# Two-layer adaptive-norm mixer network over prompt tokens and short sequences

A Trainium2 kernel in raw Bass, and a series of changes to it. Each change is traced through the code, then its result is given.

One program per engine runs in a single block, and semaphores alone order the engines. Weights arrive by DMA in the two slots of `raw`; for each step `act` writes a first part into `w_hi`, `dve` writes the remainder into `w_lo`, and PE multiplies in two halves that `half_done` counts, into `ps` banks `2 * par` and `2 * par + 1`. `epilogue` on `act` and `dve` then drains those banks with activations, gating or residual additions, while the halves of the next step are split. A second weight stream passes through the two slots of `aring` and gives the adaptive scales and shifts, four slots to a unit. `mix0` and `mix1` hold the gated linear attention of layer 0 and the spatial gating and softmax attention of layer 1.

## The inputs

The reference program's inputs, by name, type and shape:

~~~text
x_prompt: float32 [1, 256, 2048]
x_sample: float32 [8, 4, 2048]
c_prompt: float32 [1, 2048]
c_sample: float32 [8, 2048]
state_conv: float32 [8, 30, 1024]
state_gla: float32 [8, 4, 128, 256]
cache_k: float32 [8, 128, 2, 64]
cache_v: float32 [8, 128, 2, 64]
w_ada: float32 [2, 2048, 12288]
b_ada: float32 [2, 12288]
g_mix: float32 [2, 2048]
g_ffn: float32 [2, 2048]
w_in_ab: float32 [2048, 5136]
conv_w: float32 [31, 1024]
conv_b: float32 [1024]
conv_ln_g: float32 [1024]
conv_ln_b: float32 [1024]
gla_w_gate: float32 [16, 512]
gla_b_gate: float32 [512]
gla_g_norm: float32 [256]
w_in_cd: float32 [2048, 3328]
sgu_w: float32 [4, 128, 128]
sgu_b: float32 [4, 128]
sgu_ln_g: float32 [1024]
sgu_ln_b: float32 [1024]
att_sinks: float32 [16]
w_out: float32 [2, 2048, 2048]
w_ffn_gate: float32 [2, 2048, 5632]
w_ffn_up: float32 [2, 2048, 5632]
w_ffn_down: float32 [2, 5632, 2048]
g_final: float32 [2048]
~~~

## The kernel

This version passes the check below. Parts that the changes do not touch are left out, as marked.

~~~python
from contextlib import ExitStack
import concourse.bass as bass
from concourse import mybir
import numpy as np
F32 = mybir.dt.float32
F32R = mybir.dt.float32r
U32 = mybir.dt.uint32
ALU = mybir.AluOpType
ACT = mybir.ActivationFunctionType
AX = mybir.AxisListType
P = 128
D = 2048
KT = D // P
NP_TOK = 256
NSEQ, TS = 8, 4
T = NP_TOK + NSEQ * TS
S9 = 1 + NSEQ
TAPS, HIST = 31, 30
UW = HIST + NP_TOK
SW = HIST + TS
UE = UW + NSEQ * SW
CT = 8
FF_T = 44
BLK = FF_T // 2
HEADS = 4
SLOT = 2 * KT * P
ADA_N = 512
UNITS = 6 * D // ADA_N
KEYS = P + NSEQ * TS
EPS = 1e-6
GELU_2C = 2.0 * (2.0 / np.pi) ** 0.5
GELU_K = GELU_2C * 0.044715
NEG = -1e30
SLOPES = [float(np.float32(2.0 ** (-8.0 * (h + 1) / 16))) for h in range(16)]
VEC = {}
_at = 0
for _name, _n in (("g_mix", 2 * KT), ("g_ffn", 2 * KT), ("g_final", KT), ("conv_b", CT), ("conv_ln_g", CT),
                  ("conv_ln_b", CT), ("gla_b_gate", HEADS), ("gla_g_norm", 2), ("sgu_ln_g", CT), ("sgu_ln_b", CT),
                  ("b_ada", 2 * 96), ("conv_w", CT * TAPS)):
    VEC[_name] = _at
    _at += _n
NVEC = _at
class Seg:
    def __init__(self, kind, layer, bodies, m, first, unit=None, group=0):
        self.kind, self.layer, self.bodies, self.m = kind, layer, bodies, m
        self.first = first
        self.unit = unit
        self.group = group
        self.steps = bodies * m
        self.ktiles = {"zr": 8, "down": BLK // 2}.get(kind, KT)
        self.two = kind not in ("zr", "down")
        self.width = 2 * self.ktiles * P
        self.act_links = {"gate": 4, "gu": 4, "sgu": 8}.get(kind, 0)
        self.dve_links = {"gate": 2 * TAPS - 1, "zconv": 2 * TAPS - 1, "gu": 2, "out": 4,
                          "down": 2 if group else 4}.get(kind, 0)
def plan():
    segs, norm = [], "norm"
    segs += [Seg("zr", 0, 1, 1, 0), Seg("gate", 0, 4, 2, 0, 8), Seg("zconv", 0, 4, 2, 8, 12, 0),
             Seg("z", 0, 2, 2, 16, 16, 16)]
    segs += ["mix0", Seg("out", 0, 4, 2, 0, 18), norm]
    for layer in range(2):
        if layer:
            segs += [Seg("kv", 1, 1, 1, 0), Seg("q", 1, 2, 2, 1), Seg("sgu", 1, 4, 2, 5), "mix1",
                     Seg("out", 1, 4, 2, 0), norm]
        segs += [Seg("gu", layer, 11, 2, 0, None if layer else 22),
                 Seg("down", layer, 8, 2, 0, None if layer else 33, 0)]
        if layer:
            segs += [Seg("gu", 1, 11, 2, 22)]
        else:
            segs += [Seg("gu", 0, 7, 2, 22, 41), Seg("gu", 0, 4, 2, 36)]
        segs += [Seg("down", layer, 8, 2, 16, None, 1), norm]
    return segs
PLAN = plan()
SEGS = [s for s in PLAN if isinstance(s, Seg)]
_n = _sig = _gel = _x = 0
_q = KT
for _s in SEGS:
    _s.n0, _s.sig0, _s.gel0, _s.q0, _s.x0 = _n, _sig, _gel, _q, _x
    _n += _s.steps
    if _s.kind in ("gate", "gu"):
        _sig += _s.steps
    if _s.kind == "sgu":
        _sig += 2 * _s.steps
        _gel += 2 * _s.steps
        _q += CT
    if _s.kind == "z":
        _q += CT
    if _s.kind == "out" or _s.kind == "down" and _s.group:
        _q += KT
        _x += KT
STEPS = _n
for _a, _b in zip(SEGS, SEGS[1:] + [None]):
    _a.next = _b
for _a, _b in zip(PLAN, PLAN[1:]):
    if isinstance(_a, Seg):
        _a.then_wait = not isinstance(_b, Seg) or "down" in (_a.kind, _b.kind)
SGU_SEG = next(s for s in SEGS if s.kind == "sgu")
Z_SEG = next(s for s in SEGS if s.kind == "z")
SQUARES = [0, 16, 24, 40, 56, 64, 80, 96]
NORM_STATS = [1, 3, 4, 6, 7]
GLA_A = 4 * 18
def lin(i, per, c):
    return c if i is None else i * per + c
class Links:
    def __init__(self, eng, sem):
        self.eng, self.sem, self.n, self.i, self.per = eng, sem, 0, None, 0
    def value(self, n):
        return n if self.i is None else self.i * self.per + n
    def mark(self, ins):
        ins.then_inc(self.sem, 1)
        self.n += 1
        return self.n
    def wait(self, n):
        self.eng.wait_ge(self.sem, self.value(n))
    def link(self, ins):
        self.wait(self.mark(ins))
    def enter(self, i, per):
        self.i, self.per, self.start = i, per, self.n
    def leave(self, turns):
        assert self.n - self.start == self.per, (self.n - self.start, self.per)
        self.n = self.start + turns * self.per
        self.i = None
def build(nc, t, o):
    ctx = ExitStack()
    with ctx:
        def sb(name, shape, dt=F32, stack=ctx):
            return stack.enter_context(nc.sbuf_tensor(name, shape, dt))
        sems = {}
        def sem(name):
            if name not in sems:
                sems[name] = ctx.enter_context(nc.semaphore(name))
            return sems[name]
# ... lines 133 to 206 left out
        ps = ctx.enter_context(nc.psum_tensor("ps", [P, 8, 512], F32))
        ADA_BANK, LA_BANK, SEL_BANK, MEAN_BANK, STAT_BANK, M_BANK = 4, 4, 5, 5, 6, 7
# ... lines 209 to 240 left out
        LAYER_STEPS = {"out": KT // 2, "gu": FF_T, "down": 2 * KT}
        def flat(ap):
            return ap.rearrange("p a n -> p (a n)")
        def at(buf, j, lo=0, hi=None):
            hi = buf.shape[-1] if hi is None else hi
            return flat(buf[:, bass.ds(j, 1), lo:hi])
        def seqs(ap):
            return ap.rearrange("p (b t) -> p b t", t=TS)
        def flat_at(buf, j):
            return buf[:, bass.ds(j, 1)]
        def rows_s(j):
            return at(uext, j, UW, UE).rearrange("p (b w) -> p b w", w=SW)
        def taps_s(j, k):
            return rows_s(j)[:, :, k:k + TS]
        y_all = uext[:, :, 0:NP_TOK]
        y_all_s = uext[:, :, UW:UE].rearrange("p c (b w) -> p c b w", w=SW)[:, :, :, 0:TS]
        def unit_uses(u):
            return lin(u[0], 4, 4 * u[1] + (HEADS if u[1] >= 18 else 0))
        def first_unit(u):
            return u[0] is None and u[1] == 0
        def unit_no(u):
            return lin(u[0], 1, u[1])
        def steps_of(seg, i, base):
            for j in range(seg.m):
                k = seg.m * base + j
                yield lin(i, seg.m, seg.n0 + k), (seg.n0 + k) % 2, lin(i, seg.m, k)
        block = ctx.enter_context(nc.Block())
        @block.sync
        def _(sp):
# ... lines 270 to 275 left out
            def load_ada(u, s):
                if not (first_unit(u) and s < 2):
                    sp.wait_ge(ada_used, unit_no(u) * 4 + (s - 1))
                rows = t["w_ada"][bass.ds(unit_no(u) * 4 + s, 1)]
                sp.dma_start(aring[:, s % 2, :], rows.rearrange("a p n -> p (a n)")) \
                    .then_inc(ada_landed[s % 2], 16)
# ... lines 282 to 290 left out
            def mix0():
# ... lines 292 to 295 left out
                for h in range(HEADS):
                    if h < 2:
                        sp.wait_ge(ada_used, GLA_A + h - 1)
                    else:
                        sp.wait_ge(state_stored, 16 * (h - 1))
# ... lines 301 to 325 left out
            sp.dma_start(vec[:], t["vec"]).then_inc(consts_landed, 16)
            sp.dma_start(ident[:], t["ident"]).then_inc(consts_landed, 16)
            for s in range(4):
                load_ada((None, 0), s)
# ... lines 330 to 368 left out
        def _(pool):
            L = Links(pool, pool_links)
# ... lines 371 to 374 left out
            def sum_squares(n, q):
                for k in range(n):
# ... lines 377 to 381 left out
                    else:
                        pool.wait_ge(sq_added, q + k)
                        pool.tensor_tensor(ssq[:], ssq[:], sqb[:, (q + k) % 2], ALU.add).then_inc(sq_added, 1)
            sum_squares(KT, 0)
            pool.wait_ge(act_ready, KT)
# ... lines 387 to 401 left out
        def _(pe):
# ... lines 403 to 421 left out
            def ada_slot(u, s):
# ... lines 423 to 425 left out
                for j in range(4):
                    mm = pe.matmul(ps[32 * j:32 * j + 32, ADA_BANK, :], cond[:, 4 * s + j, :],
                                   aring[:, s % 2, j * ADA_N:(j + 1) * ADA_N], start=(s == 0), stop=(s == 3))
                mm.then_inc(ada_used, 1)
            def ada_turn(u):
                pe.wait_ge(ada_rows, unit_no(u) + 1)
# ... lines 432 to 437 left out
            def stat():
                k = stats[0]
                pe.wait_ge(sq_added, SQUARES[k + 1])
                if k:
                    pe.wait_ge(rstd_ready, k)
                pe.matmul(ps[:, STAT_BANK, 0:T], ones[:], ssq[:], start=True, stop=True).then_inc(stat_ready, 1)
                stats[0] += 1
            def body(seg, i, base, first=False):
# ... lines 446 to 458 left out
            def mix0():
# ... lines 460 to 470 left out
                for h in range(HEADS):
# ... lines 472 to 488 left out
                    for c in range(2):
                        pe.transpose(ps[:, 6, c * P:(c + 1) * P], gkl[:, c * P:(c + 1) * P], ident[:])
                    pe.transpose(ps[0:32, 7, 0:P], gkl[:, NP_TOK:T], ident[:]).then_inc(kl_turned, 1)
                    pe.wait_ge(qk_ready, h + 1)
                    q, k = z[:, 2 * h, :], z[:, 2 * h + 1, :]
# ... lines 494 to 512 left out
                    for b in range(2):
                        vs = slice(b * P, (b + 1) * P)
                        for c in range(4):
                            if c % 2 == 0:
                                pe.matmul(ps[:, 2 + b, 64 * c:64 * c + P], vtok[:, c // 2, vs], att[:, c // 2, :],
                                          start=True, stop=False, skip_group_check=True)
                            if c:
                                pe.matmul(ps[:, 2 + b, 64 * c:64 * c + 64], gs[:, c - 1, vs], q[:, 64 * c:64 * c + 64],
                                          start=False, stop=True, skip_group_check=True)
                        pe.matmul(ps[:, 2 + b, NP_TOK:T], vtok_s[:, vs], att_s[:], start=True, stop=False)
                        for s in range(NSEQ):
                            cols = slice(NP_TOK + TS * s, NP_TOK + TS * s + TS)
                            mm = pe.matmul(ps[:, 2 + b, cols], aring[:, h % 2, 256 * s + b * P:256 * s + (b + 1) * P],
                                           q[:, cols], start=False, stop=(s == NSEQ - 1))
                    mm.then_inc(gla_yy, 1)
                    for r in range(2):
                        if r:
                            pe.wait_ge(snew_used, 2 * h + 1)
                        for s in range(4):
                            mm = pe.matmul(ps[:, s // 2, 256 * (s % 2):256 * (s % 2) + 256], klm[:, 4 * r + s, :],
                                           vtok_s[:], start=True, stop=True)
                        mm.then_inc(snew_ready, 1)
                        if r:
                            pe.wait_ge(osq_ready, h + 1)
                    for b in range(2):
                        mm = pe.matmul(ps[:, 4, 0:T], ones[:], sqb[:, b], start=(b == 0), stop=(b == 1))
                    mm.then_inc(ms_ready, 1)
                pe.wait_ge(snew_used, 2 * HEADS)
                pe.wait_ge(gla_y, HEADS)
                pe.wait_ge(gla_rs, HEADS)
            def mix1():
                pe.wait_ge(drained, SGU_SEG.n0 + SGU_SEG.steps)
                for j in range(CT):
                    mm = pe.matmul(ps[:, MEAN_BANK, 0:T], ones[:], zv[:, j, :], start=(j == 0), stop=(j == CT - 1))
                mm.then_inc(mean_ready, 1)
                stat()
                pe.wait_ge(mix1_consts, 16 * 6)
                pe.wait_ge(wsp_ready, 2)
                pe.wait_ge(mean_used, 2)
                pe.wait_ge(rstd_ready, stats[0])
                for g in range(4):
                    pe.wait_ge(v_ln, 2 * g + 2)
                    if g:
                        pe.wait_ge(vmix_ready, g)
                    for b in range(2):
                        for c in range(2):
                            pe.transpose(ps[:, 5, (2 * c + b) * P:(2 * c + b + 1) * P], zv[:, 2 * g + b, c * P:(c + 1) * P], ident[:])
                        mm = pe.transpose(ps[0:32, 6, b * P:(b + 1) * P], zv[:, 2 * g + b, NP_TOK:T], ident[:])
                    mm.then_inc(vmix_turned, 1)
                    pe.wait_ge(vmix_ready, g + 1)
                    for b in range(2):
# ... lines 564 to 566 left out
                        vs = slice(b * P, (b + 1) * P)
                        pe.matmul(bank, ones[0:1, :], bsp[0:1, g, :], start=True, stop=False)
                        for c in range(2):
                            pe.matmul(bank[:, c * P:(c + 1) * P], vmix[:, c, vs], wsp[:, g, :], start=False, stop=False)
                        pe.matmul(bank[:, NP_TOK:T], vmix_s[:, vs], wsp_s[:, g, :], start=False, stop=True) \
                            .then_inc(mixed_ready, 1)
                pe.wait_ge(vmix_ready, 4)
                for c in range(2):
                    pe.transpose(ps[:, 5, c * P:(c + 1) * P], zkv[:, 1, c * P:(c + 1) * P], ident[:])
                pe.transpose(ps[0:32, 5, 256:384], zkv[:, 1, NP_TOK:T], ident[:]).then_inc(vtok1_turned, 1)
                for blk in range(2):
                    k0 = 0 if blk else P
                    for h in range(16):
                        g, r = h // 8, h % 8
                        gp = slice(64 * g, 64 * g + 64)
                        if 16 * blk + h >= 4:
                            pe.wait_ge(scored, 16 * blk + h - 3)
                        elif h < 2:
                            pe.wait_ge(sgu_mixed, CT)
                        if blk and h == 2:
                            pe.wait_ge(yd_ready, 1)
                        pe.matmul(ps[:, h % 4, k0:256], zq[gp, r, blk * P:(blk + 1) * P],
                                  zkv[gp, 0, blk * P - P + k0:(blk + 1) * P], start=True, stop=True).then_inc(scores_ready, 1)
                    pe.wait_ge(vtok1_ready, 1)
                    for h in range(16):
                        g, r = h // 8, h % 8
                        turn = 16 * blk + h
                        pe.wait_ge(probs_ready, turn + 1)
                        if turn >= 2:
                            pe.wait_ge(pt_ready, turn - 1)
                        for kb in range(1 - blk, 2):
                            mm = pe.transpose(ps[:, 6 + turn % 2, kb * P:(kb + 1) * P], sc[:, h, kb * P:(kb + 1) * P], ident[:])
                        mm.then_inc(pt_turned, 1)
                        pe.wait_ge(pt_ready, turn + 1)
                        if h == 0:
                            pe.wait_ge(scored, 16 * blk + 16)
                        for kb in range(1 - blk, 2):
                            mm = pe.matmul(ps[64 * g:64 * g + 64, 2 + r // 4, (r % 4) * P:(r % 4 + 1) * P],
                                           vtok1[:, blk - 1 + kb, 64 * g:64 * g + 64], ptp[:, turn % 2, kb * P:(kb + 1) * P],
                                           start=(kb == 1 - blk), stop=(kb == 1))
                        mm.then_inc(pv_done, 1)
                pe.wait_ge(kv_landed, 32)
                pe.wait_ge(qs_ready, 1)
                pe.wait_ge(yd_ready, 2)
                for s in range(NSEQ):
                    for g in range(2):
                        gp = slice(64 * g, 64 * g + 64)
                        out = ps[32 * (s % 4):32 * (s % 4) + 32, 2 * (s // 4) + g, 0:KEYS]
                        rows = qs[gp, s].rearrange("p r t -> p (r t)")
                        pe.matmul(out[:, 0:P], rows, kcache[gp, s, :], start=True, stop=True)
                        mm = pe.matmul(out[:, P:KEYS], rows, zkv[gp, 0, NP_TOK:T], start=True, stop=True)
                mm.then_inc(scores_s_ready, 1)
                pe.wait_ge(probs_s_ready, 1)
                for c in range(4):
                    pe.transpose(ps[:, 4, c * P:(c + 1) * P], sc[:, c, 0:P], ident[:])
                for c in range(4):
                    mm = pe.transpose(ps[0:32, 5, c * P:(c + 1) * P], sc[:, c, P:KEYS], ident[:])
                mm.then_inc(pts_turned, 1)
                pe.wait_ge(pts_ready, 1)
                for s in range(NSEQ):
                    for g in range(2):
                        c = 2 * (s // 4) + g
                        out = ps[64 * g:64 * g + 64, 0, 32 * s:32 * s + 32]
                        cols = slice(c * P + 32 * (s % 4), c * P + 32 * (s % 4) + 32)
                        pe.matmul(out, vcache[:, s, 64 * g:64 * g + 64], ptp[:, 0, cols], start=True, stop=False)
                        mm = pe.matmul(out, vnew[:, 64 * g:64 * g + 64], ptp[0:32, 1, cols], start=False, stop=True)
                mm.then_inc(os_ready, 1)
                pe.wait_ge(act_ready, KT * (sets[0] + 1))
# ... lines 635 to 667 left out
        def _(act):
            L = Links(act, act_links)
            sums = [0]
            def split(seg, n, par, h):
                act.wait_ge(weights_landed[par], (n - par) * 8 + 16)
                if not (isinstance(n, int) and n == 0):
                    act.wait_ge(half_done, n * 2 + (h - 1))
                w = seg.width // 2
                act.activation(w_hi[:, h, 0:w], raw[:, par, h * w:(h + 1) * w], ACT.Copy).then_inc(hi_done, 1)
            def log_terms(out, in_, scale=1.0, bias=0.0):
                L.link(act.activation(out, in_, ACT.Abs, scale=scale, bias=bias))
                L.link(act.activation(out, out, ACT.Exp, scale=-1.0))
                return act.activation(out, out, ACT.Ln, bias=one[0:out.shape[0], :])
            def make_rstd(n, bank=STAT_BANK):
                L.link(act.activation(rstd[:], ps[:, bank, 0:T], ACT.Ln, scale=1.0 / n, bias=eps[:]))
                return act.activation(rstd[:], rstd[:], ACT.Exp, scale=-0.5)
            def stat_rstd(n):
                sums[0] += 1
                act.wait_ge(stat_ready, sums[0])
                make_rstd(n).then_inc(rstd_ready, 1)
            def wait_square(q):
                if not (isinstance(q, int) and q < 2):
                    act.wait_ge(sq_added, q - 1)
            def epilogue(seg, n, par, ls):
                b0, b1 = ps[:, 2 * par, 0:T], ps[:, 2 * par + 1, 0:T]
                act.wait_ge(half_done, n * 2 + 2)
                if seg.kind != "zr":
                    act.wait_ge(drained, n)
                if seg.kind == "zr":
                    act.activation(zr[:], ps[0:16, 2 * par, 0:T], ACT.Copy).then_inc(drained, 1)
                elif seg.kind in ("zconv", "z"):
                    act.activation(at(z, ls * 2 + seg.group), b0, ACT.Copy)
                    act.activation(at(z, ls * 2 + (seg.group + 1)), b1, ACT.Copy).then_inc(drained, 1)
                elif seg.kind == "kv":
                    act.activation(zkv[:, 0, :], b0, ACT.Copy)
                    act.activation(zkv[:, 1, :], b1, ACT.Copy).then_inc(drained, 1)
                elif seg.kind == "q":
                    act.activation(at(zq, ls * 2), b0, ACT.Copy, scale=0.125)
                    act.activation(at(zq, ls * 2 + 1), b1, ACT.Copy, scale=0.125).then_inc(drained, 1)
                elif seg.kind in ("gate", "gu"):
                    k = ls + seg.sig0
                    log_terms(sg[:, 0], b1 if seg.kind == "gate" else b0).then_inc(sig_terms, 1)
                    act.wait_ge(sig_log, k + 1)
                    act.activation(sg[:, 0], sg[:, 0], ACT.Exp).then_inc(sig_ready, 1)
                    if seg.kind == "gu":
                        act.wait_ge(drained, n + 1)
                        act.activation(at(hid_hi, ls + seg.first % BLK), prod[:], ACT.Copy).then_inc(hid_hi_done, 1)
                elif seg.kind == "sgu":
                    for b, bank in enumerate((b0, b1)):
                        act.activation(sqb[:, b], bank, ACT.Square, scale=GELU_K ** 0.5).then_inc(gelu_sq, 1)
                    for b in range(2):
                        act.wait_ge(gelu_arg, ls * 2 + (seg.gel0 + b + 1))
                        log_terms(sg[:, b], sqb[:, b]).then_inc(sig_terms, 1)
                    for b in range(2):
                        act.wait_ge(sig_log, ls * 2 + (seg.sig0 + b + 1))
                        act.activation(sg[:, b], sg[:, b], ACT.Exp).then_inc(sig_ready, 1)
                elif seg.kind == "out" or seg.group:
                    for b in range(2 if seg.two else 1):
                        j = ls * 2 + b if seg.two else ls
                        act.wait_ge(x_updated, j + (seg.x0 + 1))
                        q = j + seg.q0
                        wait_square(q)
                        act.activation(sqb[:, b if seg.two else (seg.q0 + par + seg.n0) % 2], at(x, j), ACT.Square).then_inc(sq_ready, 1)
            def ada_copy(u):
                act.wait_ge(ada_used, unit_no(u) * 4 + 4)
                if not first_unit(u):
                    act.wait_ge(ada_cols, unit_no(u))
                act.activation(adarow[:], ps[:, ADA_BANK, :], ACT.Copy).then_inc(ada_rows, 1)
            def body(seg, i, base, last=False):
                for j, (n, par, ls) in enumerate(steps_of(seg, i, base)):
                    end = last and j == seg.m - 1
                    nxt = seg.next if end else seg
                    hurry = end and seg.then_wait
                    if nxt:
                        split(nxt, n + 1, 1 - par, 0)
                    if seg.unit is not None and j == 1:
                        ada_copy((i, seg.unit + base))
                    if nxt and not hurry:
                        split(nxt, n + 1, 1 - par, 1)
                    epilogue(seg, n, par, ls)
                    if nxt and hurry:
                        split(nxt, n + 1, 1 - par, 1)
            def norm(k, final=False):
                stat_rstd(D)
                layer, part = divmod(k, 2)
                shift = layer * 96 + part * 48
                for g in range(4):
                    act.wait_ge(tn_ready, 4 * k + g + 1)
                    for b in range(4):
                        j = 4 * g + b
                        if final:
                            ins = act.activation(tn[:, g % 2, b, :], tn[:, g % 2, b, :], ACT.Copy,
                                                 scale=vec[:, VEC["g_final"] + j:VEC["g_final"] + j + 1])
                        else:
                            ins = act.activation(tn[:, g % 2, b, 0:NP_TOK], tn[:, g % 2, b, 0:NP_TOK], ACT.Identity,
                                                 scale=amod[:, j, 0:1], bias=mods[:, shift + j, 0:1])
                    if final:
                        ins.then_inc(y_ready, 1)
                        continue
                    L.link(ins)
                    act.wait_ge(tn_samples, 4 * k + g + 1)
                    act.activation(act_hi[:, 4 * g:4 * g + 4, :], tn[:, g % 2], ACT.Copy).then_inc(nhi_done, 1)
            def mix0():
# ... lines 771 to 795 left out
                for h in range(HEADS):
# ... lines 797 to 813 left out
                    act.activation(sg[:], sg[:], ACT.Exp).then_inc(gsig_ready, 1)
                    act.wait_ge(gla_yy, h + 1)
                    act.activation(sqb[:], ps[:, 2:4, 0:T], ACT.Square).then_inc(osq_ready, 1)
                    act.wait_ge(ms_ready, h + 1)
# ... lines 818 to 820 left out
            def mix1():
# ... lines 822 to 842 left out
                act.activation(act_hi[:, 0:CT, :], zu[:], ACT.Copy).then_inc(mixhi_done, 1)
                for blk in range(2):
                    k0 = 0 if blk else P
                    act.wait_ge(row_max, blk + 1)
                    act.activation(small[:, 2, :], small[:, 2, :], ACT.Exp).then_inc(sink_exp, 1)
                    for h in range(16):
                        act.activation(sc[:, h, k0:256], sc[:, h, k0:256], ACT.Exp, bias=small[:, 1, h:h + 1],
                                       accum_out=small[:, 3, h:h + 1]).then_inc(exps, 1)
                    for h in range(16):
                        turn = 16 * blk + h
                        act.wait_ge(pt_turned, turn + 1)
                        if turn >= 2:
                            act.wait_ge(pv_done, turn - 1)
                        act.activation(ptp[:, turn % 2, k0:256], ps[:, 6 + turn % 2, k0:256], ACT.Copy).then_inc(pt_ready, 1)
                act.wait_ge(row_max, 3)
                act.activation(small[:, 2, 0:4], small[:, 2, 0:4], ACT.Exp).then_inc(sink_exp, 1)
                for c in range(4):
                    act.activation(sc[:, c, 0:KEYS], sc[:, c, 0:KEYS], ACT.Exp, bias=small[:, 1, c:c + 1],
                                   accum_out=small[:, 3, c:c + 1]).then_inc(exps, 1)
                act.wait_ge(pts_turned, 1)
                act.wait_ge(pv_done, 32)
                act.activation(ptp[:, 0, :], ps[:, 4, :], ACT.Copy)
                act.activation(ptp[0:32, 1, :], ps[0:32, 5, :], ACT.Copy).then_inc(pts_ready, 1)
                act.wait_ge(yd_ready, 3)
                act.activation(act_hi[:, CT:KT, :], zq[:], ACT.Copy).then_inc(mixhi_done, 1)
            act.preload_act_table_set("natural_log_exp_and_others")
            act.wait_ge(ones_set, 4)
            act.wait_ge(cond_landed, 16)
            cols = sg[:, 0, 0:KT * S9].rearrange("p (k s) -> p k s", s=S9)
            log_terms(cols, cond[:, :, 0:S9]).then_inc(cond_terms, 1)
            act.wait_ge(cond_log, 1)
            act.activation(cols, cols, ACT.Exp).then_inc(cond_sig, 1)
            act.wait_ge(x_landed, 16)
            for j in range(KT):
                wait_square(j)
                act.activation(sqb[:, j % 2], x[:, j, :], ACT.Square).then_inc(sq_ready, 1)
            act.wait_ge(cond_ready, 1)
            ada_copy((None, 0))
            with act.Fori(0, 7) as i:
                ada_copy((i, 1))
            split(SEGS[0], 0, 0, 0)
            split(SEGS[0], 0, 0, 1)
            norms = 0
            for seg in ["norm"] + PLAN:
                if seg == "norm":
                    norm(norms, final=norms == 4)
# ... lines 889 to 893 left out
                else:
                    if seg.bodies == 2:
                        body(seg, None, 0)
                    elif seg.bodies > 2:
                        with act.Fori(0, seg.bodies - 1) as i:
                            L.enter(i, seg.act_links)
                            body(seg, i, 0)
# ... lines 901 to 903 left out
        def _(dve):
            L = Links(dve, dve_links)
            def split_lo(seg, n, par, h):
                dve.wait_ge(hi_done, n * 2 + (h + 1))
                w = seg.width // 2
                dve.tensor_tensor(w_lo[:, h, 0:w], raw[:, par, h * w:(h + 1) * w], w_hi[:, h, 0:w].bitcast(F32),
                                  ALU.subtract).then_inc(split_done, 1)
# ... lines 911 to 930 left out
            def epilogue(seg, n, par, ls):
                if seg.kind in ("zr", "zconv", "z", "kv", "q"):
                    return
                b0, b1 = ps[:, 2 * par, 0:T], ps[:, 2 * par + 1, 0:T]
                dve.wait_ge(half_done, n * 2 + 2)
                dve.wait_ge(drained, n)
                if seg.kind in ("gate", "gu"):
                    k = ls + seg.sig0
                    s, gate_bank = sg[:, 0], b1 if seg.kind == "gate" else b0
                    dve.wait_ge(sig_terms, k + 1)
                    dve.scalar_tensor_tensor(s, gate_bank, 0.0, s, ALU.min, ALU.subtract).then_inc(sig_log, 1)
                    dve.wait_ge(sig_ready, k + 1)
                    if seg.kind == "gate":
                        dve.tensor_tensor(at(uext, ls, HIST, UW), b0[:, 0:NP_TOK], s[:, 0:NP_TOK], ALU.mult)
                        dve.tensor_tensor(rows_s(ls)[:, :, HIST:SW], seqs(b0[:, NP_TOK:T]), seqs(s[:, NP_TOK:T]),
                                          ALU.mult).then_inc(drained, 1)
                    else:
                        hid = ls + (seg.sig0 - CT - (2 * CT if seg.layer else 0))
                        if not (isinstance(hid, int) and hid == 0):
                            dve.wait_ge(hid_ready, hid)
                        L.link(dve.tensor_tensor(prod[:], b0, s, ALU.mult))
                        dve.tensor_tensor(prod[:], prod[:], b1, ALU.mult).then_inc(drained, 1)
                        j = ls + seg.first % BLK
                        dve.wait_ge(hid_hi_done, hid + 1)
                        dve.tensor_tensor(at(hid_lo, j), prod[:], at(hid_hi, j).bitcast(F32), ALU.subtract) \
                            .then_inc(hid_ready, 1)
                elif seg.kind == "sgu":
                    for b, bank in enumerate((b0, b1)):
                        dve.wait_ge(gelu_sq, ls * 2 + (seg.gel0 + b + 1))
                        dve.scalar_tensor_tensor(sqb[:, b], sqb[:, b], GELU_2C, bank, ALU.add, ALU.mult) \
                            .then_inc(gelu_arg, 1)
                    for b in range(2):
                        dve.wait_ge(sig_terms, ls * 2 + (seg.sig0 + b + 1))
                        dve.scalar_tensor_tensor(sg[:, b], sqb[:, b], 0.0, sg[:, b], ALU.min, ALU.subtract) \
                            .then_inc(sig_log, 1)
                    for b, (bank, out) in enumerate(((b0, zu), (b1, zv))):
                        dve.wait_ge(sig_ready, ls * 2 + (seg.sig0 + b + 1))
                        ins = dve.tensor_tensor(at(out, ls), bank, sg[:, b], ALU.mult)
                    ins.then_inc(drained, 1)
                elif seg.kind == "out":
                    resid(seg, b0, ls * 2, 0, None, x_updated)
                    resid(seg, b1, ls * 2 + 1, 1, drained, x_updated)
                else:
                    resid(seg, b0, ls, 0, drained, x_updated if seg.group else None)
            def conv(j, taps, marks):
                w = VEC["conv_w"]
                if 0 in taps:
                    if not (isinstance(j, int) and j == 0):
                        dve.wait_ge(conv_ready, j)
                    if L.n:
                        L.wait(L.n)
                for k in taps:
                    wk = flat_at(vec, j * TAPS + (w + k))
                    for s in range(2):
# ... lines 985 to 989 left out
                        if k == 0:
                            ins = dve.tensor_scalar(out, row, wk, flat_at(vec, j + VEC["conv_b"]), ALU.mult, ALU.add)
                        else:
                            ins = dve.scalar_tensor_tensor(out, row, wk, acc, ALU.mult, ALU.add)
                        if k == TAPS - 1 and s:
                            ins.then_inc(conv_ready, 1)
                        else:
                            marks[s] = L.mark(ins)
            def ada_bias(u):
                dve.wait_ge(ada_cols, unit_no(u) + 1)
                b = bass.ds(unit_no(u) * 4 + VEC["b_ada"], 4)
                dve.tensor_tensor(mods[:, bass.ds(unit_no(u) * 4, 4), :],
                                  ps[:, SEL_BANK, 0:64].rearrange("p (q s) -> p q s", s=16)[:, :, 0:S9],
                                  vec[:, b].unsqueeze(2).to_broadcast([P, 4, S9]), ALU.add).then_inc(ada_biased, 1)
            def body(seg, i, base, last=False):
                marks = [0, 0]
                for j, (n, par, ls) in enumerate(steps_of(seg, i, base)):
                    end = last and j == seg.m - 1
                    nxt = seg.next if end else seg
                    hurry = end and seg.then_wait
                    if nxt:
                        split_lo(nxt, n + 1, 1 - par, 0)
                        if not hurry:
                            split_lo(nxt, n + 1, 1 - par, 1)
                    epilogue(seg, n, par, ls)
                    if nxt and hurry:
                        split_lo(nxt, n + 1, 1 - par, 1)
                    if seg.unit is not None and j == 1:
                        ada_bias((i, seg.unit + base))
                    if seg.kind in ("gate", "zconv"):
                        tile = lin(i, 1, base + (4 if seg.kind == "zconv" else 0))
                        dve.wait_ge(drained, n + 1)
                        conv(tile, range(0, 16) if j == 0 else range(16, TAPS), marks)
            def norm(k, final=False):
                layer, part = divmod(k, 2)
                if not final:
                    scale = layer * 96 + part * 48 + KT
                    g = VEC["g_ffn" if part else "g_mix"] + KT * layer
                    L.link(dve.scalar_tensor_tensor(amod[:], mods[:, scale:scale + KT, :], 1.0,
                                                    vec[:, g:g + KT].unsqueeze(2).to_broadcast([P, KT, S9]),
                                                    ALU.add, ALU.mult))
                shift = layer * 96 + part * 48
                base = KT * [0, 2, 3, 5, 6][k]
                if base:
                    dve.wait_ge(act_ready, base)
                dve.wait_ge(rstd_ready, NORM_STATS[k])
                def scaled(g):
                    if final and g >= 2:
                        dve.wait_ge(y_stored[g % 2], 16)
                    elif g >= 2:
                        dve.wait_ge(act_ready, base + 4 * (g - 1))
                    dve.tensor_tensor(tn[:, g % 2], x[:, 4 * g:4 * g + 4, :],
                                      rstd[:].unsqueeze(1).to_broadcast([P, 4, T]), ALU.mult).then_inc(tn_ready, 1)
                def samples(g):
                    dve.wait_ge(tn_ready, 4 * k + g + 1)
                    cols = tn[:, g % 2, :, NP_TOK:T].rearrange("p k (b t) -> p k b t", t=TS)
                    js = slice(4 * g, 4 * g + 4)
                    L.link(dve.tensor_tensor(cols, cols, amod[:, js, 1:S9].unsqueeze(3).to_broadcast([P, 4, NSEQ, TS]), ALU.mult))
                    dve.tensor_tensor(cols, cols, mods[:, shift + 4 * g:shift + 4 * g + 4, 1:S9].unsqueeze(3)
                                      .to_broadcast([P, 4, NSEQ, TS]), ALU.add).then_inc(tn_samples, 1)
                def lo(g):
                    dve.wait_ge(nhi_done, 4 * k + g + 1)
                    js = slice(4 * g, 4 * g + 4)
                    dve.tensor_tensor(act_lo[:, js, :], tn[:, g % 2], act_hi[:, js, :].bitcast(F32), ALU.subtract) \
                        .then_inc(act_ready, 4)
                for g in range(4):
                    scaled(g)
                    if not final:
                        samples(g)
                        if g:
                            lo(g - 1)
                if not final:
                    lo(3)
# ... lines 1063 to 1075 left out
            def mix0():
# ... lines 1077 to 1096 left out
                for h in range(HEADS):
# ... lines 1098 to 1135 left out
                    dve.scalar_tensor_tensor(sg[:], z[:, 16 + 2 * h:18 + 2 * h, :], 0.0, sg[:], ALU.min, ALU.subtract) \
                        .then_inc(gsig_log, 1)
                    dve.wait_ge(gla_yy, h + 1)
                    for r in range(2):
                        dve.wait_ge(snew_ready, 2 * h + r + 1)
# ... lines 1141 to 1166 left out
            def denominators(n):
                L.link(dve.tensor_tensor(small[:, 4, 0:n], small[:, 3, 0:n], small[:, 2, 0:n], ALU.add))
                L.link(dve.reciprocal(small[:, 5, 0:n], small[:, 4, 0:n]))
            def mix1():
# ... lines 1171 to 1182 left out
                for blk in range(2):
                    k0 = 0 if blk else P
                    for h in range(16):
                        dve.wait_ge(scores_ready, 16 * blk + h + 1)
                        if blk:
                            dve.wait_ge(pt_turned, h + 1)
                        dve.scalar_tensor_tensor(sc[:, h, k0:256], dist[:, k0:256], SLOPES[h], ps[:, h % 4, k0:256],
                                                 ALU.mult, ALU.add).then_inc(scored, 1)
                    dve.wait_ge(scored, 16 * blk + 16)
                    attend(sc[:, :, k0:256], 16, sinks[:, 0:16])
                    dve.wait_ge(exps, 16 * blk + 16)
                    dve.wait_ge(sink_exp, blk + 1)
                    denominators(16)
                    for h in range(16):
                        dve.tensor_scalar(sc[:, h, k0:256], sc[:, h, k0:256], small[:, 5, h:h + 1], None, ALU.mult) \
                            .then_inc(probs_ready, 1)
                    dve.wait_ge(pv_done, 16 * blk + 16)
                    dve.wait_ge(qs_ready, 1)
                    dve.tensor_copy(zq[:, :, blk * P:(blk + 1) * P],
                                    ps[:, 2:4, :].rearrange("p a (r n) -> p (a r) n", n=P)).then_inc(yd_ready, 1)
                dve.wait_ge(scores_s_ready, 1)
                L.link(dve.tensor_tensor(sc[:, 0:4, 0:KEYS], ps[:, 0:4, 0:KEYS], bias_s[:], ALU.add))
# ... lines 1205 to 1211 left out
                for s in range(NSEQ):
                    ins = dve.tensor_copy(zq[:, :, NP_TOK + TS * s:NP_TOK + TS * (s + 1)],
                                          ps[:, 0, 32 * s:32 * s + 32].rearrange("p (r t) -> p r t", t=TS))
                ins.then_inc(yd_ready, 1)
                dve.wait_ge(mixhi_done, CT + HEADS + 2)
                dve.tensor_tensor(act_lo[:, CT:KT, :], zq[:], act_hi[:, CT:KT, :].bitcast(F32), ALU.subtract).then_inc(act_ready, CT)
# ... lines 1218 to 1251 left out
def tiles(w):
    k, n = w.shape
    return w.reshape(k // P, P, n // P, P).transpose(2, 1, 0, 3).reshape(n // P, P, k)
def paired(a, b):
    return np.concatenate([a, b], axis=2)
def columns(v):
    return v.reshape(-1, P).T
def kernel(**inputs):
# ... lines 1260 to 1289 left out
    f["sgu_wsT"] = np.tile(a["sgu_w"][:, :TS, :TS].transpose(2, 0, 1), (NSEQ, 1, NSEQ))
    f["sgu_bT"] = np.concatenate([a["sgu_b"], a["sgu_b"], np.tile(a["sgu_b"][:, :TS], (1, NSEQ))], axis=1)[None]
    sinks_p = np.broadcast_to(a["att_sinks"], (P, 16))
    sinks_s = np.tile(np.repeat(a["att_sinks"].reshape(2, 8), TS, axis=1).T, (4, 2))
    f["sinks"] = np.concatenate([sinks_p, sinks_s], axis=1)
    f["ident"] = np.eye(P)
    f["sel"] = np.tile(np.eye(32, S9), (4, 1))
# ... lines 1297 to 1299 left out
    f["causal64"] = np.tile((s_ <= q_)[:, None], (2, 2, 1)).astype(np.uint32)
# ... lines 1301 to 1321 left out
    for name, v in f.items():
        v = np.ascontiguousarray(v, dtype=v.dtype if v.dtype == np.uint32 else np.float32)
        arrays[f"in_{name}"] = v
        t[name] = nc.dram_tensor(f"in_{name}", v.shape, mybir.dt.from_np(v.dtype), kind="ExternalInput").ap()
    for name, shape in outs.items():
        o[name] = nc.dram_tensor(f"out_{name}", shape, F32, kind="ExternalOutput").ap()
# ... lines 1328 to 1342 left out
~~~

## The check

Each version is built for the chip and then run in the instruction-level simulator with its race detector on. The run must end, and the outputs must be finite and agree with the reference within bounds. A version can fail by a data race (a PSUM bank conflict among them), a semaphore race, a deadlock, NaN or inf, wrong values, a read of memory that it has not written, or a refusal by the build. The simulator fills memory that was never written with NaN and refuses most reads of bytes that still belong to an earlier tile.

## Change 1, to the kernel above

~~~diff
--- before.py
+++ after.py
@@ -91,9 +91,6 @@
 STEPS = _n
 for _a, _b in zip(SEGS, SEGS[1:] + [None]):
     _a.next = _b
-for _a, _b in zip(PLAN, PLAN[1:]):
-    if isinstance(_a, Seg):
-        _a.then_wait = not isinstance(_b, Seg) or "down" in (_a.kind, _b.kind)
 SGU_SEG = next(s for s in SEGS if s.kind == "sgu")
 Z_SEG = next(s for s in SEGS if s.kind == "z")
 SQUARES = [0, 16, 24, 40, 56, 64, 80, 96]
@@ -737,15 +734,12 @@
                 for j, (n, par, ls) in enumerate(steps_of(seg, i, base)):
                     end = last and j == seg.m - 1
                     nxt = seg.next if end else seg
-                    hurry = end and seg.then_wait
                     if nxt:
                         split(nxt, n + 1, 1 - par, 0)
                     if seg.unit is not None and j == 1:
                         ada_copy((i, seg.unit + base))
-                    if nxt and not hurry:
-                        split(nxt, n + 1, 1 - par, 1)
                     epilogue(seg, n, par, ls)
-                    if nxt and hurry:
+                    if nxt:
                         split(nxt, n + 1, 1 - par, 1)
             def norm(k, final=False):
                 stat_rstd(D)
@@ -1006,13 +1000,10 @@
                 for j, (n, par, ls) in enumerate(steps_of(seg, i, base)):
                     end = last and j == seg.m - 1
                     nxt = seg.next if end else seg
-                    hurry = end and seg.then_wait
                     if nxt:
                         split_lo(nxt, n + 1, 1 - par, 0)
-                        if not hurry:
-                            split_lo(nxt, n + 1, 1 - par, 1)
                     epilogue(seg, n, par, ls)
-                    if nxt and hurry:
+                    if nxt:
                         split_lo(nxt, n + 1, 1 - par, 1)
                     if seg.unit is not None and j == 1:
                         ada_bias((i, seg.unit + base))
~~~

The change drops `then_wait` and makes `body` on both `act` and `dve` always issue the second half's `split` and `split_lo` after `epilogue`. Two things are to be checked: whether every wait inside `epilogue` for step `n` can be met before half 1 of step `n + 1` is split, and whether `w_hi` and `w_lo` are overwritten only after the matmuls counted by `half_done` have read them.

`epilogue` for step n, on each engine where the kind has work, waits for `half_done` at 2n + 2, which PE reaches with the two halves of step n. Its further waits for `gate` and `gu` pass between the two engines: `act` raises `sig_terms`, `dve` answers with `sig_log`, `act` with `sig_ready`, and then `drained` and `hid_hi_done` follow. The printed waits of the other kinds are met by the two `epilogue` calls themselves or, for `sq_added`, by `pool`. Between `act` and `dve`, half 1 of step n + 1 is awaited through `hi_done` at 2n + 4 in `split_lo`. That call now stands behind `epilogue` on `dve`, as the matching `split` does on `act`, so neither engine needs half 1 while the exchange is open.

`split` for half 1 of step n + 1 waits for `half_done` at 2(n + 1) + 0 = 2n + 2, so `w_hi[:, 1]` is rewritten after step n's half 1. `split_lo` has no such wait, but its `hi_done` count is the increment of that very `split`, so `w_lo[:, 1]` inherits the order. Halves are still split in the order 0, 1, so every count names the same half.

Verdict: it passes the check.

Result: the version passed the check.

## Change 2, to the kernel above

~~~diff
--- before.py
+++ after.py
@@ -1006,13 +1006,10 @@
                 for j, (n, par, ls) in enumerate(steps_of(seg, i, base)):
                     end = last and j == seg.m - 1
                     nxt = seg.next if end else seg
-                    hurry = end and seg.then_wait
                     if nxt:
                         split_lo(nxt, n + 1, 1 - par, 0)
-                        if not hurry:
-                            split_lo(nxt, n + 1, 1 - par, 1)
                     epilogue(seg, n, par, ls)
-                    if nxt and hurry:
+                    if nxt:
                         split_lo(nxt, n + 1, 1 - par, 1)
                     if seg.unit is not None and j == 1:
                         ada_bias((i, seg.unit + base))
~~~

The change makes `body` on `dve` always issue the second `split_lo` after `epilogue`, while `body` on `act` keeps choosing its order by `hurry`. Two things are to be checked: whether the differing orders on the two engines leave no circular wait through `hi_done`, `split_done`, `half_done` and `drained`, and whether `w_hi[:, 1]` and `raw` stay unchanged until the later `split_lo` has read them.

On `act`, an ordinary step issues `split` for halves 0 and 1 of step n + 1 and then `epilogue` of step n. Half 1 waits for `half_done` at 2n + 2, and PE's half 1 of step n takes the `w_lo[:, 1]` that `split_lo` of step n made. `dve` issues that call behind its `epilogue` of step n - 1, whose partner on `act` stands a whole step earlier. Of the `split_lo` calls for step n + 1, `epilogue` of step n on `dve` then follows the half 0 call alone, which needs `hi_done` at 2n + 3, already issued. Each wait points to earlier work, so no circle closes. Where `hurry` holds, both engines run `epilogue` first.

The next writer of `w_hi[:, 1]` is the `split` of step n + 2, behind `half_done` at 2n + 4. Those matmuls consume the `w_lo[:, 1]` that the later `split_lo` writes. For `raw`, each `split_lo` carries its own `split_done` increment, and the calls keep their order, half 0 then half 1. A given count therefore still stands for the same completed reads.

Verdict: it passes the check.

Result: the version passed the check.

## Change 3, on top of change 1

This one passes the check and is taken as given; later changes start from it.

~~~diff
--- before.py
+++ after.py
@@ -859,7 +859,6 @@
                 act.activation(ptp[0:32, 1, :], ps[0:32, 5, :], ACT.Copy).then_inc(pts_ready, 1)
                 act.wait_ge(yd_ready, 3)
                 act.activation(act_hi[:, CT:KT, :], zq[:], ACT.Copy).then_inc(mixhi_done, 1)
-            act.preload_act_table_set("natural_log_exp_and_others")
             act.wait_ge(ones_set, 4)
             act.wait_ge(cond_landed, 16)
             cols = sg[:, 0, 0:KT * S9].rearrange("p (k s) -> p k s", s=S9)
~~~

## Change 4, on top of change 3

~~~diff
--- before.py
+++ after.py
@@ -534,6 +534,9 @@
                     for b in range(2):
                         mm = pe.matmul(ps[:, 4, 0:T], ones[:], sqb[:, b], start=(b == 0), stop=(b == 1))
                     mm.then_inc(ms_ready, 1)
+                    pe.wait_ge(gla_yy, h + 1)
+                    pe.matmul(ps[0:32, 7, 300:332], ident[:, 0:32], ident[:, 0:32], start=True, stop=True) \
+                        .then_inc(ada_used, 1)
                 pe.wait_ge(snew_used, 2 * HEADS)
                 pe.wait_ge(gla_y, HEADS)
                 pe.wait_ge(gla_rs, HEADS)
@@ -580,8 +583,6 @@
                             pe.wait_ge(scored, 16 * blk + h - 3)
                         elif h < 2:
                             pe.wait_ge(sgu_mixed, CT)
-                        if blk and h == 2:
-                            pe.wait_ge(yd_ready, 1)
                         pe.matmul(ps[:, h % 4, k0:256], zq[gp, r, blk * P:(blk + 1) * P],
                                   zkv[gp, 0, blk * P - P + k0:(blk + 1) * P], start=True, stop=True).then_inc(scores_ready, 1)
                     pe.wait_ge(vtok1_ready, 1)
@@ -597,6 +598,8 @@
                         pe.wait_ge(pt_ready, turn + 1)
                         if h == 0:
                             pe.wait_ge(scored, 16 * blk + 16)
+                            if blk:
+                                pe.wait_ge(yd_ready, 1)
                         for kb in range(1 - blk, 2):
                             mm = pe.matmul(ps[64 * g:64 * g + 64, 2 + r // 4, (r % 4) * P:(r % 4 + 1) * P],
                                            vtok1[:, blk - 1 + kb, 64 * g:64 * g + 64], ptp[:, turn % 2, kb * P:(kb + 1) * P],
~~~

The change adds a `gla_yy` wait and a small matmul incrementing `ada_used` to each head of `mix0`, and moves the `yd_ready` wait in `mix1` from the score matmuls to the `ptp` matmuls. Two things are to be checked: whether the `ada_used` thresholds in `load_ada` and `ada_copy` still match completed `ada_slot` work, and whether second-block scores enter `ps` banks 2 and 3 only after the `zq` copy.

In `load_ada`, slot k = 4 * unit + s waits for `ada_used` at k - 1, which should mean that slot k - 2, the last user of `aring[:, s % 2, :]`, has been consumed. Units 0 to 17 precede `mix0` and give 72, the value of `GLA_A`. The new matmul adds four, so the count is 76 before unit 18 uses a slot. Unit 18's slot 2 waits for 73, which head 0 of `mix0` now supplies in place of slot 0's matmuls. Slots 0 and 2 both write `aring[:, 0, :]`, and the second DMA starts with no wait on the first. The Trainium skill's page "DMA: Bandwidth & Descriptors" says completion is not FIFO per issuing engine, so the two writes race. `ada_copy` for unit 18 has its 76 early too, and no longer waits for that unit's `ada_slot` matmuls.

In block 1, the score of head 2 enters bank 2 behind `scored` at 15 alone, while `dve` may still copy banks 2 and 3. That second fault lies in layer 1, after unit 18's loads.

Verdict: it fails with a data race.

Result: the version failed with a data race.

~~~text
RaceCondition: Single-core race (core 0)
WRITE(aring) without proper synchronization with prior op WRITE(aring) that updates ada_landed0 to 624, but this WRITE only waited on ada_landed0 >= 608. Both are SDMA packets (numbered per (queue, engine) ring, over the whole run, in the order their producers registered them): prior is packets on HWDGE queue of SP (qSPDynamicHW) engines 0,1,2,3,4,5,6,7,8,9,10,11,12,13,14,15 (#134 on engine 0); current is packets on HWDGE queue of SP (qSPDynamicHW) engines 0,1,2,3,4,5,6,7,8,9,10,11,12,13,14,15 (#137 on engine 0): same ring (engine 0), but no packet from #134 up to (not including) #137 carries  [cut]
[cut]
~~~
